# A change to a kernel

A Trainium2 kernel in Tile. Each change is traced through the code before it is run; then its result is given, and at the end why.

## The inputs

From the reference program:

~~~python
D_MODEL = 1024
BATCH = 1
SEQ = 2048
DEPTH = 1
GLA_HEADS = 4
GLA_DK = 64
GLA_DV = 128
GLA_QK_WIDTH = GLA_HEADS * GLA_DK
GLA_WIDTH = GLA_HEADS * GLA_DV
GATE_RANK = 16
GATE_NORMALIZER = 16.0
CHUNK = 64
CONV_WIDTH = D_MODEL // 2
CONV_GROUPS = 8
CONV_K = 3
MIX_WIDTH = GLA_WIDTH + CONV_WIDTH
D_FF = int(math.ceil(8 * D_MODEL / 3 / 256) * 256)
NORM_EPS = 1e-6
COL_Q = GLA_QK_WIDTH
COL_K = GLA_QK_WIDTH
COL_V = GLA_WIDTH
COL_G = GLA_WIDTH
COL_A = GATE_RANK
COL_CB = CONV_WIDTH
COL_CC = CONV_WIDTH
COL_CH = CONV_WIDTH
IN_COLS = COL_Q + COL_K + COL_V + COL_G + COL_A + COL_CB + COL_CC + COL_CH
kernel_name = "hymba_gla_shortconv_block"
_drawn_inputs = setup_inputs
def setup_inputs(seed: int = 0) -> dict:
    key = jax.random.key(seed)
    ks = jax.random.split(key, 16)
    f32 = jnp.float32
    n = lambda k, shape, scale: (jax.random.normal(k, shape, f32) * scale)
    return {
        "x": n(ks[0], (BATCH, SEQ, D_MODEL), 1.0),
        "norm1_g": 1.0 + n(ks[1], (DEPTH, D_MODEL), 0.02),
        "w_in": n(ks[2], (DEPTH, D_MODEL, IN_COLS), D_MODEL ** -0.5),
        "w_gate_up": n(ks[3], (DEPTH, GATE_RANK, GLA_QK_WIDTH), GATE_RANK ** -0.5),
        "b_gate": n(ks[4], (DEPTH, GLA_QK_WIDTH), 0.01),
        "gla_norm_g": 1.0 + n(ks[5], (DEPTH, GLA_DV), 0.02),
        "conv_w": n(ks[6], (DEPTH, CONV_K, CONV_WIDTH), CONV_K ** -0.5),
        "w_out": n(ks[7], (DEPTH, MIX_WIDTH, D_MODEL), MIX_WIDTH ** -0.5),
        "norm2_g": 1.0 + n(ks[8], (DEPTH, D_MODEL), 0.02),
        "w_ffn_gate": n(ks[9], (DEPTH, D_MODEL, D_FF), D_MODEL ** -0.5),
        "w_ffn_up": n(ks[10], (DEPTH, D_MODEL, D_FF), D_MODEL ** -0.5),
        "w_ffn_down": n(ks[11], (DEPTH, D_FF, D_MODEL), D_FF ** -0.5),
        "norm_f_g": 1.0 + n(ks[12], (D_MODEL,), 0.02),
    }
def setup_inputs(seed=0):
    import zlib
    import numpy as np
    out = dict(_drawn_inputs(seed))
    spreads = {}
    factors = {'b_gate': 8.0, 'gla_norm_g': 6.834, 'norm2_g': 4.98, 'norm_f_g': 2.887}
    for name, (base, spread) in spreads.items():
        noise = np.random.default_rng([zlib.crc32(name.encode()), seed]).standard_normal(out[name].shape)
        drawn = base * np.exp(spread * noise) if base else spread * noise
        out[name] = __import__('jax').numpy.asarray(drawn.astype(out[name].dtype))
    for name, factor in factors.items():
        out[name] = (out[name] * factor).astype(out[name].dtype)
    return out
~~~

## The kernel

This version passes the check below.

~~~python
from contextlib import ExitStack
from itertools import chain
import concourse.bass as bass
import concourse.tile as tile
from concourse import mybir
from concourse._compat import with_exitstack
from concourse.masks import make_identity
F32 = mybir.dt.float32
F32R = mybir.dt.float32r
U32 = mybir.dt.uint32
AF = mybir.ActivationFunctionType
ALU = mybir.AluOpType
PSUM = bass.MemoryType.PSUM
DRAM = bass.MemoryType.DRAM
P = 128
D = 1024
SEQ = 2048
PB = 512
NB = SEQ // PB
KD = D // P
PT = PB // P
HEADS = 4
DFF = 2816
NF = DFF // P
EPS = 1e-6
PRODUCTS = [
    ("A11", "B11"), ("S2", "T2"), ("S1", "T1"), ("S3", "T3"),
    ("A12", "B21"), ("A22", "T4"), ("S4", "B22"),
]
C_G1, C_G2, C_GF, C_BG, C_GN, C_CW = 0, 8, 16, 24, 26, 27
N_SMALL = 39
@with_exitstack
def tile_hymba_block(ctx, tc, x, xt, win, wa, wgu, wout, wffn, wdown, wdown_first, small, out):
    nc = tc.nc
    act, dve, pool, pe = nc.scalar, nc.vector, nc.gpsimd, nc.tensor
    def pool_of(name, bufs, **kw):
        return ctx.enter_context(tc.tile_pool(name=name, bufs=bufs, **kw))
    const = pool_of("const", 1)
    opp = pool_of("opp", 28)
    rawp = pool_of("rawp", 2)
    wqp = pool_of("wqp", 4)
    tp = pool_of("tp", 9)
    bx = pool_of("bx", 11)
    tiny = pool_of("tiny", 2)
    ps = pool_of("ps", 8, space=PSUM)
    dram = pool_of("dram", 1, space=DRAM)
    ident = const.tile([P, P], F32, name="ident")
    make_identity(nc, ident)
    ones = const.tile([P, P], F32, name="ones")
    dve.memset(ones[:], 1.0)
    mask = const.tile([P, 2, P], F32, name="mask")
    dve.memset(mask[:], 1.0)
    pool.affine_select(
        out=mask[:], in_=mask[:], compare_op=ALU.is_ge, fill=0.0, base=0,
        pattern=[[0, 2], [1, P]], channel_multiplier=-1,
    )
    one_t = ones[:, 0:1]
    sml = const.tile([P, N_SMALL], F32, name="sml")
    nc.sync.dma_start(sml[:], small)
    wgu_sb = const.tile([P, 256], F32, name="wgu_sb")
    wa_sb = const.tile([P, KD, 32], F32, name="wa_sb")
    scores = const.tile([P, HEADS, P], F32, name="scores")
    dve.memset(scores[:], 0.0)
    carry = const.tile([P, HEADS, P], F32, name="carry")
    dve.memset(carry[:], 0.0)
    state = [const.tile([P, P], F32, name=f"state{i}") for i in range(2)]
    halo = const.tile([P, 4, 2], F32, name="halo")
    dve.memset(halo[:], 0.0)
    def scratch(name, n):
        return [
            [dram.tile([P, PB], F32, name=f"{name}{b}_{i}") for i in range(n)] for b in range(NB)
        ]
    s_kq, s_d, s_v, s_g = scratch("sk", 4), scratch("sd", 2), scratch("sv", 4), scratch("sg", 4)
    s_mix, s_x1 = scratch("sm", 4), scratch("sx", KD)
    s_act = [
        [
            {n: dram.tile([P, PB], F32, name=f"sa{half}_{m}_{n}") for _, n in PRODUCTS}
            for m in range(NF // 2)
        ]
        for half in range(2)
    ]
    s_gla = [dram.tile([P, HEADS, PB], F32, name=f"sgla{b}") for b in range(NB)]
    s_rb = [dram.tile([P, PB], F32, name=f"srb{b}") for b in range(NB)]
    def col(c):
        return sml[:, c : c + 1]
    def bank(name="mm"):
        return ps.tile([P, PB], F32, name=name, tag="mm")
    def tt(name):
        return tp.tile([P, PB], F32, name=name, tag="t")
    def bt(name, shape=(P, PB)):
        return bx.tile(list(shape), F32, name=name, tag="b")
    def load(dst, src):
        return nc.sync.dma_start(dst, src)
    def store(dst, src):
        nc.scalar.dma_start(dst, src)
    last_hi = []
    def split(src, hi, lo):
        last_hi[:] = [act.activation(hi, src, AF.Copy)]
        return dve.tensor_tensor(lo, src, hi.bitcast(F32), ALU.subtract)
    def rsqrt(y, v, l, y0):
        act.activation(l, v, AF.Ln)
        act.activation(y0, l, AF.Exp, scale=-0.5)
        dve.tensor_tensor(l, y0, y0, ALU.mult)
        dve.scalar_tensor_tensor(l, l, -0.5, v, ALU.mult, ALU.mult)
        dve.scalar_tensor_tensor(y, l, 1.5, y0, ALU.add, ALU.mult)
    def column_rstd(ssq, n):
        tot = bank("tot")
        pe.matmul(tot[:], ones[:], ssq[:], start=True, stop=True)
        finish_rstd(ssq, tot, n)
        return ssq
    def finish_rstd(v, tot, n):
        l, y0 = bt("l"), bt("y0")
        dve.tensor_scalar(v[:], tot[:], 1.0 / n, EPS, ALU.mult, ALU.add)
        rsqrt(v[:], v[:], l[:], y0[:])
    background = []
    pace = [0]
    def step():
        while background:
            try:
                next(background[0])
                return
            except StopIteration:
                background.pop(0)
    def tick():
        pace[0] += 1
        if pace[0] % 2 == 0:
            step()
    def drain_background(until=lambda: False):
        while background and not until():
            step()
    def split_op(src):
        o = opp.tile([P, 2, PB], F32R, name="op", tag="op")
        split(src, o[:, 0, :], o[:, 1, :])
        return o
    def no_operands():
        return {b: [] for _, b in PRODUCTS}
    def build(quad, ops):
        def put(n, src):
            ops[n].append(split_op(src[:]))
        for k in range(4):
            b11 = quad(k, 0)
            put("B11", b11)
            b12 = quad(k, 1)
            t1 = bt("t1")
            pool.tensor_tensor(t1[:], b12[:], b11[:], ALU.subtract)
            put("T1", t1)
            b21 = quad(k + 4, 0)
            put("B21", b21)
            b22 = quad(k + 4, 1)
            pool.tensor_tensor(t1[:], b22[:], t1[:], ALU.subtract)
            put("T2", t1)
            pool.tensor_tensor(b12[:], b22[:], b12[:], ALU.subtract)
            put("T3", b12)
            pool.tensor_tensor(t1[:], t1[:], b21[:], ALU.subtract)
            put("T4", t1)
            put("B22", b22)
            yield
    def build_first(quad, w, later):
        ops = {b: [] for _, b in PRODUCTS}
        h, o = {}, {}
        quarters = ("A11", "A12"), ("A21", "A22")
        los = []
        for j in range(2):
            for r in range(2):
                o[r, j] = bank()
            for k in range(KD):
                with ExitStack() as stack:
                    if len(los) > 1:
                        stack.enter_context(tc.issue_after(los[-2].ins))
                    h[k, j] = quad(k, j)
                x = opp.tile([P, 2, PB], F32R, name="op", tag="op")
                los.append(split(h[k, j][:], x[:, 0, :], x[:, 1, :]))
                if (j, k) == (0, 3):
                    rbs[1] = column_rstd(later, D)
                name = ("B11", "B12")[j] if k < 4 else ("B21", "B22")[j]
                ops.setdefault(name, []).append(x)
                c = slice(k % 4 * P, (k % 4 + 1) * P)
                for r in range(2):
                    q = w[quarters[r][k // 4]]
                    pe.matmul(o[r, j][:], q[:, 0, c], x[:, 0, :], start=k == 0, stop=False)
                    pe.matmul(o[r, j][:], q[:, 0, c], x[:, 1, :], start=False, stop=False)
                    pe.matmul(o[r, j][:], q[:, 1, c], x[:, 0, :], start=False, stop=k == KD - 1)
        for k in range(4):
            t1 = bt("t1")
            b11, b12, b21, b22 = h[k, 0], h[k, 1], h[k + 4, 0], h[k + 4, 1]
            for n, y, a, b in (
                ("T1", t1, b12, b11), ("T2", t1, b22, t1), ("T3", b12, b22, b12), ("T4", t1, t1, b21)
            ):
                pool.tensor_tensor(y[:], a[:], b[:], ALU.subtract)
                ops[n].append(split_op(y[:]))
        return ops, [(r, j, o[r, j], True) for j in range(2) for r in range(2)]
    def weight_quarter(src):
        n = src.shape[-1]
        h = wqp.tile([P, 2, PB], F32R, name="wq", tag="wq")[:, :, 0:n]
        split(src, h[:, 0, :], h[:, 1, :])
        return h
    def raw_weights(src):
        n = src.shape[-1]
        raw = rawp.tile([P, 4 * PB], F32, name="raw", tag="raw")[:, 0 : 4 * n]
        raw = raw.rearrange("p (a n) -> p a n", a=4)
        load(raw, src)
        return raw
    def unit_weights(src):
        raw = raw_weights(src)
        n = src.shape[-1]
        a11, a12, a22, a21 = [raw[:, i, :] for i in range(4)]
        s1 = rawp.tile([P, PB], F32, name="s1", tag="s1", bufs=1)[:, 0:n]
        w = {"A11": weight_quarter(a11)}
        pool.tensor_tensor(s1, a21, a22, ALU.add)
        pool.tensor_tensor(a21, a11, a21, ALU.subtract)
        pool.tensor_tensor(a11, s1, a11, ALU.subtract)
        w["S2"] = weight_quarter(a11)
        w["S1"] = weight_quarter(s1)
        w["S3"] = weight_quarter(a21)
        w["A12"] = weight_quarter(a12)
        w["A22"] = weight_quarter(a22)
        pool.tensor_tensor(a12, a12, a11, ALU.subtract)
        w["S4"] = weight_quarter(a12)
        return w
    def product_step(o, w, op, k, first):
        n = len(op)
        c = slice(k * P, (k + 1) * P)
        wh, wl = w[:, 0, c], w[:, 1, c]
        xh, xl = op[k][:, 0, :], op[k][:, 1, :]
        pe.matmul(o[:], wh, xh, start=first and k == 0, stop=False, skip_group_check=True)
        pe.matmul(o[:], wh, xl, start=False, stop=False, skip_group_check=True)
        pe.matmul(o[:], wl, xh, start=False, stop=k == n - 1, skip_group_check=True)
    def unit(src, ops, wide=()):
        w = unit_weights(src)
        o = [None] * 7
        def mul(i, bank_of=None):
            if i in wide:
                return
            o[i] = bank() if bank_of is None else o[bank_of]
            n, m = PRODUCTS[i]
            for k in range(len(ops[m])):
                product_step(o[i], w[n], ops[m], k, bank_of is None)
            tick()
        for i in wide:
            o[i] = bank()
        for k in range(4 if wide else 0):
            for i in wide:
                n, m = PRODUCTS[i]
                product_step(o[i], w[n], ops[m], k, True)
            step()
        mul(0)
        p1 = tt("p1")
        act.activation(p1[:], o[0][:], AF.Copy)
        mul(1)
        u2 = tt("u2")
        dve.tensor_tensor(u2[:], o[1][:], p1[:], ALU.add)
        mul(2)
        if wide:
            mul(3)
            dve.tensor_tensor(p1[:], u2[:], o[3][:], ALU.add)
        else:
            mul(3, 1)
            dve.tensor_tensor(p1[:], o[1][:], p1[:], ALU.add)
        c22 = tt("c22")
        dve.tensor_tensor(c22[:], o[2][:], p1[:], ALU.add)
        if wide:
            dve.tensor_tensor(u2[:], u2[:], o[2][:], ALU.add)
            mul(4)
            c11 = tt("c11")
            act.activation(c11[:], o[0][:], AF.Copy)
            dve.tensor_tensor(c11[:], o[4][:], c11[:], ALU.add)
        else:
            mul(4, 0)
            c11 = o[0]
        mul(5)
        dve.tensor_tensor(p1[:], p1[:], o[5][:], ALU.subtract)
        mul(6, None if wide else 2)
        dve.tensor_tensor(u2[:], u2[:], o[6 if wide else 2][:], ALU.add)
        return [(0, 0, c11, not wide), (1, 1, c22, False), (1, 0, p1, False), (0, 1, u2, False)]
    def settled(c, in_psum):
        if not in_psum:
            return c
        s = tt("c11")
        act.activation(s[:], c[:], AF.Copy)
        return s
    def silu(c, in_psum):
        s = tt("sg") if in_psum else c
        act.activation(s[:], c[:], AF.Silu)
        return s
    rbs = {}
    def row_stats(b):
        ssq = tiny.tile([P, PT, 2], F32, name="ssq", tag="ssq")
        for t in range(PT):
            for e in range(2):
                xn = bt("xn")
                r0 = b * PB + t * P
                load(xn[:], x[r0 : r0 + P, e * PB : (e + 1) * PB])
                act.activation(xn[:], xn[:], AF.Square, accum_out=ssq[:, t, e : e + 1])
            yield
        v, l, y0 = [tiny.tile([P, PT], F32, name=n, tag=n) for n in ("msq", "rl", "ry")]
        dve.tensor_tensor(v[:], ssq[:, :, 0], ssq[:, :, 1], ALU.add)
        dve.tensor_scalar(v[:], v[:], 1.0 / D, EPS, ALU.mult, ALU.add)
        rsqrt(v[:], v[:], l[:], y0[:])
        rb_ps = bank("rb_ps")
        for t in range(PT):
            rep = tiny.tile([P, P], F32, name="rep", tag="rep")
            dve.tensor_copy(rep[:], v[:, t : t + 1].to_broadcast([P, P]))
            pe.transpose(rb_ps[:, t * P : (t + 1) * P], rep[:], ident[:])
        rb = bt("rb2")
        act.activation(rb[:], rb_ps[:], AF.Copy)
        store(s_rb[b][:], rb[:])
    raws, first_weights, last_load = {}, {}, []
    def first_stats():
        for j in range(2):
            for k in range(KD):
                h = bt("h") if j else tt("h")
                raws[j, k] = h
                last_load[:] = [load(h[:], xt[j, :, k, :])]
            if j == 0:
                raw = raw_weights(win[0])
        ssq = [tiny.tile([P, PB], F32, name="rb2", tag="rb") for _ in range(2)]
        for j in range(2):
            for k in range(KD):
                if k == 0:
                    act.activation(ssq[j][:], raws[j, k][:], AF.Square)
                else:
                    q = opp.tile([P, 2, PB], F32, name="q", tag="op")
                    act.activation(q[:, 0, :], raws[j, k][:], AF.Square)
                    add = pool if j else dve
                    add.tensor_tensor(ssq[j][:], ssq[j][:], q[:, 0, :], ALU.add)
            if j == 0:
                rbs[0] = column_rstd(ssq[0], D)
                for n, i in (("A11", 0), ("A21", 3), ("A12", 1), ("A22", 2)):
                    first_weights[n] = weight_quarter(raw[:, i, :])
        return ssq[1]
    def scaled(src, g, rb, h=None):
        if h is None:
            h = bt("h")
            load(h[:], src)
        dve.scalar_tensor_tensor(h[:], h[:], g, rb[:], ALU.mult, ALU.mult)
        return h
    def build_h(half, later):
        a = [bank("a_ps") for _ in range(2)]
        for j in range(2):
            b = 2 * half + j
            if half:
                rbs[b] = tiny.tile([P, PB], F32, name="rb2", tag="rb")
                load(rbs[b][:], s_rb[b][:])
        def quad(k, j):
            h = scaled(
                xt[2 * half + j, :, k, :], col(C_G1 + k), rbs[2 * half + j],
                raws.get((2 * half + j, k)),
            )
            p0 = 32 * (k % 4)
            pe.matmul(
                a[j][p0 : p0 + 32, :], wa_sb[:, k, :], h[:], start=k < 4, stop=k >= 4,
                tile_position=(0, p0), skip_group_check=True,
            )
            return h
        first = None
        if half == 0:
            ops, first = build_first(quad, first_weights, later)
        else:
            ops = no_operands()
            for _ in build(quad, ops):
                pass
        a_sb = [bt("a_sb") for _ in range(2)]
        for j in range(2):
            act.activation(a_sb[j][:], a[j][:], AF.Copy)
            background.append(forget_gate(2 * half + j, a_sb[j]))
        return ops, first
    def forget_gate(b, a_sb):
        em, dn, el = [
            tiny.tile([P, 2, PT], F32, name=n, tag=n, bufs=4) for n in ("em", "dn", "el")
        ]
        for i in range(2):
            z = bank("z")
            pe.matmul(z[:], wgu_sb[:, i * P : (i + 1) * P], a_sb[:], start=True, stop=True)
            bg = col(C_BG + i)
            t1, t2 = bt("g1"), bt("g2")
            act.activation(t1[:], z[:], AF.Abs, bias=bg)
            dve.tensor_scalar(t2[:], z[:], bg, 0.0, ALU.add, ALU.min)
            act.activation(t1[:], t1[:], AF.Exp, scale=-1.0)
            act.activation(t1[:], t1[:], AF.Ln, bias=one_t)
            dve.tensor_tensor(t2[:], t2[:], t1[:], ALU.subtract)
            for t in range(PT):
                s = slice(t * P, (t + 1) * P)
                dve.tensor_tensor_scan(t1[:, s], ones[:], t2[:, s], 0.0, ALU.mult, ALU.add)
            bs = t1.rearrange("p (a b) -> p a b", b=P)
            dd = t2.rearrange("p (a b) -> p a b", b=P)
            act.activation(em[:, i, :], bs[:, :, 63], AF.Exp, scale=1.0 / 16.0)
            dve.tensor_tensor(dd, bs, bs[:, :, 63:64].to_broadcast([P, PT, P]), ALU.subtract)
            act.activation(el[:, i, :], dd[:, :, P - 1], AF.Exp, scale=1.0 / 16.0)
            dve.tensor_tensor(dn[:, i, :], em[:, i, :], el[:, i, :], ALU.mult)
            store(s_d[b][i][:], t2[:])
            yield
        decays[b] = em, dn, el
    def in_proj(half, ops, first):
        def units():
            for u in range(12):
                with ExitStack() as stack:
                    if half == 0 and u == 1:
                        stack.enter_context(tc.issue_after(last_load[0].ins))
                    yield first if u == 0 and first else unit(win[u], ops)
        units = units()
        for dst, i0 in ((s_kq, 0), (s_kq, 2), (s_v, 0), (s_v, 2)):
            for r, j, c, p in next(units):
                store(dst[2 * half + j][i0 + r][:], settled(c, p)[:])
        for i0 in (0, 2):
            for r, j, c, p in next(units):
                store(s_g[2 * half + j][i0 + r][:], silu(c, p)[:])
        background.append(gla_half(half))
        for i0 in (0, 2):
            cc = {(r, j): settled(c, p) for r, j, c, p in next(units)}
            ch = {(r, j): c for r, j, c, _ in next(units)}
            for r in range(2):
                i = i0 + r
                for j in range(2):
                    s = tp.tile([P, PB + 2], F32, name="u", tag="t")
                    dve.tensor_tensor(s[:, 2:], ch[r, j][:], cc[r, j][:], ALU.mult)
                    dve.tensor_copy(s[:, 0:2], halo[:, i, :])
                    dve.tensor_copy(halo[:, i, :], s[:, PB : PB + 2])
                    y = cc[r, j]
                    dve.tensor_scalar(y[:], s[:, 0:PB], col(C_CW + i), None, ALU.mult)
                    for n in (1, 2):
                        dve.scalar_tensor_tensor(
                            y[:], s[:, n : n + PB], col(C_CW + 4 * n + i), y[:], ALU.mult, ALU.add
                        )
            for r, j, c, _ in next(units):
                y = cc[r, j]
                dve.tensor_tensor(y[:], c[:], y[:], ALU.mult)
                store(s_mix[2 * half + j][i0 + r][:], y[:])
    def gla_half(half):
        chunks = [(b, t) for b in (2 * half, 2 * half + 1) for t in range(PT)]
        nxt = gla_load(*chunks[0])
        for n, (b, t) in enumerate(chunks):
            cur = nxt
            s = gla_scores(b, t, *cur)
            yield
            if n + 1 < len(chunks):
                nxt = gla_load(*chunks[n + 1])
            o = gla_outputs(b, t, *s)
            yield
            gla_finish(b, t, *o)
            done.add((b, t))
            yield
    decays = {}
    done = set()
    def gla_load(b, t):
        s = slice(t * P, (t + 1) * P)
        kq, e, vt, g = [bt(n, (P, 4, P)) for n in ("kq", "ee", "vt", "gt")]
        for dst, src in ((kq, s_kq[b]), (e[:, 2:4, :], s_d[b]), (vt, s_v[b]), (g, s_g[b])):
            for i, r in enumerate(src):
                load(dst[:, i, :], r[:, s])
        act.activation(e[:, 0:2, :], e[:, 2:4, :], AF.Exp, scale=-1.0 / 16.0)
        act.activation(e[:, 2:4, :], e[:, 2:4, :], AF.Exp, scale=1.0 / 16.0)
        dve.tensor_tensor(kq[:, 0:2, :], kq[:, 0:2, :], e[:, 0:2, :], ALU.mult)
        dve.scalar_tensor_tensor(
            kq[:, 2:4, :], kq[:, 2:4, :], 0.125, e[:, 2:4, :], ALU.mult, ALU.mult
        )
        return kq, e, vt, g
    def gla_scores(b, t, kq, kt, v, g):
        sc = [ps.tile([P, 2, P], F32, name="sc", tag="mm") for _ in range(2)]
        for i in range(2):
            for e in range(2):
                r = slice(64 * e, 64 * e + 64)
                pe.matmul(sc[e][:, i, :], kq[r, i, :], kq[r, 2 + i, :], start=True, stop=True)
        smv = scores.rearrange("p (i e) c -> p e i c", e=2)
        for e in range(2):
            dve.copy_predicated(smv[:, e], mask[:].bitcast(U32), sc[e][:])
        kt_ps = ps.tile([P, 2, P], F32, name="kt_ps", tag="mm")
        for i in range(2):
            pe.transpose(kt_ps[:, i, :], kq[:, i, :], ident[:])
        v_ps = ps.tile([P, HEADS, P], F32, name="v_ps", tag="mm")
        for h in range(HEADS):
            pe.transpose(v_ps[:, h, :], v[:, h, :], ident[:])
        act.activation(kt[:, 0:2, :], kt_ps[:], AF.Copy)
        act.activation(v[:], v_ps[:], AF.Copy)
        if b or t:
            em = decays[b][0]
            for h in range(HEADS):
                i, r = h // 2, slice(64 * (h % 2), 64 * (h % 2) + 64)
                act.activation(carry[r, h, :], state[i][r, :], AF.Copy, scale=em[r, i, t : t + 1])
        return kq, kt, v, g
    def gla_outputs(b, t, kq, kt, v, g):
        first = b == 0 and t == 0
        _, dn, el = decays[b]
        o = ps.tile([P, HEADS, P], F32, name="o_ps", tag="mm")
        for h in range(HEADS):
            pe.matmul(o[:, h, :], v[:, h, :], scores[:, h, :], start=True, stop=first)
            if not first:
                pe.matmul(o[:, h, :], carry[:, h, :], kq[:, 2 + h // 2, :], start=False, stop=True)
        if b < NB - 1 or t < PT - 1:
            kv = ps.tile([P, 2, P], F32, name="kv", tag="mm")
            for i in range(2):
                for e in range(2):
                    pe.matmul(
                        kv[64 * e : 64 * e + 64, i, :], kt[:, i, 64 * e : 64 * e + 64],
                        v[:, 2 * i + e, :], start=True, stop=True,
                    )
            for i in range(2):
                last = el[:, i, t : t + 1]
                if first:
                    dve.tensor_scalar(state[i][:], kv[:, i, :], last, None, ALU.mult)
                else:
                    kvs = tiny.tile([P, P], F32, name="kvs", tag="kvs")
                    dve.tensor_scalar(kvs[:], kv[:, i, :], last, None, ALU.mult)
                    dve.scalar_tensor_tensor(
                        state[i][:], state[i][:], dn[:, i, t : t + 1], kvs[:], ALU.mult, ALU.add
                    )
        o2 = o.rearrange("p h c -> p (h c)")
        osb, sq = bt("osb"), bt("sq")
        act.activation(osb[:], o2, AF.Copy)
        act.activation(sq[:], o2, AF.Square)
        return osb, sq, g
    def gla_finish(b, t, osb, sq, g):
        rs = column_rstd(sq, P)
        dve.scalar_tensor_tensor(osb[:], osb[:], col(C_GN), rs[:], ALU.mult, ALU.mult)
        ov = osb.rearrange("p (h c) -> p h c", c=P)
        dve.tensor_tensor(ov, ov, g[:], ALU.mult)
        store(s_gla[b][:, :, t * P : (t + 1) * P], ov)
    def plain_weights(src, n):
        raw = rawp.tile([P, 4, PB], F32, name="raw", tag="raw")
        load(raw[:, 0:n, :], src)
        for i in range(n):
            h = weight_quarter(raw[:, i, :])
            for k in range(4):
                yield h[:, 0, k * P : (k + 1) * P], h[:, 1, k * P : (k + 1) * P]
    def sum_squares(ssq, y, first):
        if first:
            act.activation(ssq[:], y, AF.Square)
        else:
            q = tt("q")
            act.activation(q[:], y, AF.Square)
            pool.tensor_tensor(ssq[:], ssq[:], q[:], ALU.add)
    def build_mix(half):
        ops = []
        for k in range(KD):
            pair = []
            for j in range(2):
                b = 2 * half + j
                m = bt("m")
                load(m[:], s_gla[b][:, k, :] if k < HEADS else s_mix[b][k - HEADS][:])
                pair.append(split_op(m[:]))
            ops.append(pair)
        return ops
    def rb_later(ssq, b):
        yield
        rb = column_rstd(ssq, D)
        store(s_rb[b][:], rb[:])
        yield
    def out_proj(half, ops):
        ssq = [tiny.tile([P, PB], F32, name=f"ssx{j}", tag=f"ssx{j}", bufs=1) for j in range(2)]
        ws = chain.from_iterable(plain_weights(wout[u], 4) for u in range(4))
        for d0 in range(0, KD, 2):
            o = {(e, j): bank() for e in range(2) for j in range(2)}
            for k in range(KD):
                for e in range(2):
                    wh, wl = next(ws)
                    for j in range(2):
                        m = ops[k][j]
                        pe.matmul(o[e, j][:], wh, m[:, 0, :], start=k == 0, stop=False)
                        pe.matmul(o[e, j][:], wh, m[:, 1, :], start=False, stop=False)
                    for j in range(2):
                        pe.matmul(
                            o[e, j][:], wl, ops[k][j][:, 0, :], start=False, stop=k == KD - 1
                        )
                tick()
            for e in range(2):
                for j in range(2):
                    b, dt = 2 * half + j, d0 + e
                    y = tt("y")
                    load(y[:], xt[b, :, dt, :])
                    dve.tensor_tensor(y[:], y[:], o[e, j][:], ALU.add)
                    store(s_x1[b][dt][:], y[:])
                    sum_squares(ssq[j], y[:], dt == 0)
        for j in range(2):
            background.append(rb_later(ssq[j], 2 * half + j))
    def build_h2(half):
        rb = []
        for j in range(2):
            r = tiny.tile([P, PB], F32, name="rb2", tag="rb")
            load(r[:], s_rb[2 * half + j][:])
            rb.append(r)
        ops = no_operands()
        steps = build(lambda k, j: scaled(s_x1[2 * half + j][k][:], col(C_G2 + k), rb[j]), ops)
        for k, _ in enumerate(steps):
            if k == 2:
                drain_background()
        return ops
    def ffn_up(half, ops):
        for m in range(NF // 2):
            us = unit(wffn[2 * m], ops, range(7) if m == 0 else ())
            sg = {(r, j): silu(c, p) for r, j, c, p in us}
            for r, j, c, _ in unit(wffn[2 * m + 1], ops):
                s = sg[r, j]
                dve.tensor_tensor(s[:], c[:], s[:], ALU.mult)
            b11, b12, b21, b22 = [sg[r, j] for r in range(2) for j in range(2)]
            t1, t2, t3, t4 = [bt(n) for n in ("t1", "t2", "t3", "t4")]
            dst = s_act[half][m]
            for n, y in (("B11", b11), ("B21", b21), ("B22", b22)):
                store(dst[n][:], y[:])
            for y, p, q in ((t1, b12, b11), (t2, b22, t1), (t3, b22, b12), (t4, t2, b21)):
                pool.tensor_tensor(y[:], p[:], q[:], ALU.subtract)
            background.append(store_later(dst, zip(("T1", "T2", "T3", "T4"), (t1, t2, t3, t4))))
    def store_later(dst, values):
        for n, y in values:
            yield
            with tc.issue_after(last_hi[0].ins):
                store(dst[n][:], y[:])
    def build_act(half, ms):
        ops = {n: [] for _, n in PRODUCTS}
        for _, n in PRODUCTS:
            for m in ms:
                a = bt("av")
                load(a[:], s_act[half][m][n][:])
                ops[n].append(split_op(a[:]))
        return ops
    def ffn_down(half):
        ssq = [tiny.tile([P, PB], F32, name=f"ssx{j}", tag=f"ssx{j}", bufs=1) for j in range(2)]
        y = {}
        for u, m0 in enumerate((0, 2, 5, 8)):
            ms = range(m0, m0 + (3 if u else 2))
            last = u == 3
            if last:
                drain_background()
            ops = build_act(half, ms)
            if u == 0:
                for d in range(KD):
                    pair = opp.tile([P, 2, PB], F32, name="y", tag="op") if d < KD - 1 else None
                    for j in range(2):
                        y[d, j] = bt("y")[:] if pair is None else pair[:, j, :]
                        load(y[d, j], s_x1[2 * half + j][d][:])
            for d0 in range(0, KD, 2):
                src = wdown[4 * u - 4 + d0 // 2] if u else wdown_first[d0 // 2]
                for r, j, c, p in unit(src, ops):
                    yy = y[d0 + r, j]
                    (pool if (r, j) == (1, 1) else dve).tensor_tensor(yy, c[:], yy, ALU.add)
                    if last:
                        sum_squares(ssq[j], yy, d0 == 0 and r == j)
        def finish():
            yield
            rb = [column_rstd(ssq[j], D) for j in range(2)]
            yield
            for d in range(KD):
                for j in range(2):
                    yy = y[d, j]
                    dve.scalar_tensor_tensor(yy, yy, col(C_GF + d), rb[j][:], ALU.mult, ALU.mult)
                    store(out[2 * half + j, :, d, :], yy)
        background.append(finish())
    act.preload_act_table_set("natural_log_exp_and_others")
    later = first_stats()
    load(wa_sb[:], wa)
    load(wgu_sb[:], wgu)
    for half in range(2):
        ops, first = build_h(half, later)
        if half == 0:
            background.extend([row_stats(2), row_stats(3)])
        in_proj(half, ops, first)
    for half in range(2):
        drain_background(lambda: (2 * half + 1, PT - 1) in done)
        out_proj(half, build_mix(half))
    for half in range(2):
        ffn_up(half, build_h2(half))
        ffn_down(half)
    drain_background()
_INS = ["x", "xt", "win", "wa", "wgu", "wout", "wffn", "wdown", "wdown_first", "small"]
_OUTS = [((NB, P, KD, PB), "float32")]
def _layout(i):
    import numpy as np
    c = np.ascontiguousarray
    x = np.asarray(i["x"])[0]
    w = np.asarray(i["w_in"])[0]
    q, k, v, g, a = 0, 256, 512, 1024, 1536
    cb, cc, ch = 1552, 2064, 2576
    def tiles(m, c0):
        return m[:, c0 : c0 + P].reshape(-1, P, P)
    def unit(m, c0, c1):
        t0, t1 = tiles(m, c0), tiles(m, c1)
        quads = [t0[:4], t0[4:], t1[4:], t1[:4]]
        return np.stack(quads).transpose(2, 0, 1, 3).reshape(P, 4, PB)
    win = [unit(w, s, s + P) for s in (k, q, v, v + 256, g, g + 256)]
    for i0 in (0, 256):
        win += [unit(w, s + i0, s + i0 + P) for s in (cc, ch, cb)]
    wa = np.zeros((P, KD, 32), w.dtype)
    wa[:, :, :16] = w[:, a : a + 16].reshape(KD, P, 16).transpose(1, 0, 2)
    wgu = np.zeros((4, 32, 256), w.dtype)
    wgu[:, :16] = np.asarray(i["w_gate_up"])[0]
    wg, wu = np.asarray(i["w_ffn_gate"])[0], np.asarray(i["w_ffn_up"])[0]
    ff = []
    for m in range(NF // 2):
        ff += [unit(s, 2 * m * P, (2 * m + 1) * P) for s in (wg, wu)]
    def stream(m, n, group):
        t = np.stack([tiles(m, d * P) for d in range(KD)])
        t = t.reshape(KD // group, group, -1, P, P).transpose(0, 2, 1, 3, 4).reshape(n, 16, P, P)
        return t.transpose(0, 2, 1, 3).reshape(n, P, 4, PB)
    wd = np.asarray(i["w_ffn_down"])[0]
    def down(m0, n):
        us = []
        for d0 in range(0, KD, 2):
            t0, t1 = [tiles(wd, (d0 + e) * P)[2 * m0 : 2 * (m0 + n)] for e in range(2)]
            us.append(np.stack([t0[0::2], t0[1::2], t1[1::2], t1[0::2]]))
        return np.stack(us).transpose(0, 3, 1, 2, 4).reshape(-1, P, 4, n * P)
    small = np.concatenate(
        [
            np.asarray(i["norm1_g"])[0].reshape(8, P),
            np.asarray(i["norm2_g"])[0].reshape(8, P),
            np.asarray(i["norm_f_g"]).reshape(8, P),
            np.asarray(i["b_gate"])[0].reshape(2, P),
            np.asarray(i["gla_norm_g"])[0].reshape(1, P),
            np.asarray(i["conv_w"])[0].reshape(12, P),
        ]
    ).T
    return {
        "x": c(x),
        "xt": c(x.reshape(NB, PB, KD, P).transpose(0, 3, 2, 1)),
        "win": c(np.stack(win)),
        "wa": wa,
        "wgu": wgu.reshape(P, 256),
        "wout": c(stream(np.asarray(i["w_out"])[0], 4, 2)),
        "wffn": c(np.stack(ff)),
        "wdown": c(np.concatenate([down(m0, 3) for m0 in (2, 5, 8)])),
        "wdown_first": c(down(0, 2)),
        "small": c(small),
    }
def kernel(**inputs):
    import numpy as _np
    import concourse.bacc as _bacc
    import concourse.tile as _tile
    from concourse import mybir as _mybir
    from concourse.bass_utils import run_bass_kernel_spmd as _run
    nc = _bacc.Bacc("TRN2", target_bir_lowering=False, num_devices=1)
    given = _layout(inputs)
    arrays, args = {}, []
    for name in _INS:
        a = given[name]
        arrays[f"in_{name}_dram"] = a
        args.append(
            nc.dram_tensor(
                f"in_{name}_dram", a.shape, _mybir.dt.from_np(a.dtype), kind="ExternalInput"
            ).ap()
        )
    for i, (shape, dtype) in enumerate(_OUTS):
        dt = _mybir.dt.from_np(_np.dtype(dtype))
        args.append(nc.dram_tensor(f"out_{i}_dram", shape, dt, kind="ExternalOutput").ap())
    with _tile.TileContext(nc, schedule_with_timeline_sim=True) as tc:
        tile_hymba_block(tc, *args)
    r = _run(nc, [arrays], core_ids=[0])
    o = r.results[0]["out_0_dram"]
    return o.transpose(0, 3, 2, 1).reshape(1, SEQ, D)
~~~

## The check

Each version is built for the chip and then run in the instruction-level simulator with its race detector on. The run must end, and the outputs must be finite and agree with the reference within bounds. A version can fail by a data race, a semaphore race, a deadlock, NaN or inf, wrong values, a read of memory that it has not written, or a refusal by the build. The simulator fills memory that was never written with NaN and refuses most reads of bytes that still belong to an earlier tile. Tile gives a tile its slot at its first write; tiles of one tag take their slots in the order in which the code first writes them, while other ready work may be reordered; a deadlock over slots is found when the kernel is built.

## Change 1, to the kernel above

~~~diff
--- before.py
+++ after.py
@@ -22,6 +22,8 @@
 HEADS = 4
 DFF = 2816
 NF = DFF // P
+GROUPS = (0, 2, 5, 8)
+LAST_GROUP = GROUPS[-1]
 EPS = 1e-6
 PRODUCTS = [
     ("A11", "B11"), ("S2", "T2"), ("S1", "T1"), ("S3", "T3"),
@@ -74,7 +76,10 @@
     s_mix, s_x1 = scratch("sm", 4), scratch("sx", KD)
     s_act = [
         [
-            {n: dram.tile([P, PB], F32, name=f"sa{half}_{m}_{n}") for _, n in PRODUCTS}
+            {
+                n: dram.tile([P, PB], F32, name=f"sa{half}_{m}_{n}")
+                for n in ("B11", "B12", "B21", "B22", "T1", "T2", "T3", "T4")
+            }
             for m in range(NF // 2)
         ]
         for half in range(2)
@@ -134,27 +139,39 @@
         return o
     def no_operands():
         return {b: [] for _, b in PRODUCTS}
-    def build(quad, ops):
+    def build(quad, ops, split_first=False):
         def put(n, src):
             ops[n].append(split_op(src[:]))
-        for k in range(4):
-            b11 = quad(k, 0)
-            put("B11", b11)
-            b12 = quad(k, 1)
-            t1 = bt("t1")
-            pool.tensor_tensor(t1[:], b12[:], b11[:], ALU.subtract)
-            put("T1", t1)
-            b21 = quad(k + 4, 0)
-            put("B21", b21)
+        def finish(k, t1, b12):
             b22 = quad(k + 4, 1)
             pool.tensor_tensor(t1[:], b22[:], t1[:], ALU.subtract)
             put("T2", t1)
             pool.tensor_tensor(b12[:], b22[:], b12[:], ALU.subtract)
             put("T3", b12)
+            b21 = quad(k + 4, 0)
+            put("B21", b21)
             pool.tensor_tensor(t1[:], t1[:], b21[:], ALU.subtract)
             put("T4", t1)
             put("B22", b22)
-            yield
+        if split_first:
+            t1, b12 = [], []
+            for k in range(4):
+                t1.append(quad(k, 0))
+                put("B11", t1[k])
+            for k in range(4):
+                b12.append(quad(k, 1))
+                pool.tensor_tensor(t1[k][:], b12[k][:], t1[k][:], ALU.subtract)
+                put("T1", t1[k])
+            for k in range(4):
+                finish(k, t1[k], b12[k])
+            return
+        for k in range(4):
+            b11, b12 = quad(k, 0), quad(k, 1)
+            t1 = bt("t1")
+            put("B11", b11)
+            pool.tensor_tensor(t1[:], b12[:], b11[:], ALU.subtract)
+            put("T1", t1)
+            finish(k, t1, b12)
     def build_first(quad, w, later):
         ops = {b: [] for _, b in PRODUCTS}
         h, o = {}, {}
@@ -357,8 +374,7 @@
             ops, first = build_first(quad, first_weights, later)
         else:
             ops = no_operands()
-            for _ in build(quad, ops):
-                pass
+            build(quad, ops)
         a_sb = [bt("a_sb") for _ in range(2)]
         for j in range(2):
             act.activation(a_sb[j][:], a[j][:], AF.Copy)
@@ -540,7 +556,8 @@
             ops.append(pair)
         return ops
     def rb_later(ssq, b):
-        yield
+        for _ in range(4):
+            yield
         rb = column_rstd(ssq, D)
         store(s_rb[b][:], rb[:])
         yield
@@ -578,10 +595,7 @@
             load(r[:], s_rb[2 * half + j][:])
             rb.append(r)
         ops = no_operands()
-        steps = build(lambda k, j: scaled(s_x1[2 * half + j][k][:], col(C_G2 + k), rb[j]), ops)
-        for k, _ in enumerate(steps):
-            if k == 2:
-                drain_background()
+        build(lambda k, j: scaled(s_x1[2 * half + j][k][:], col(C_G2 + k), rb[j]), ops, True)
         return ops
     def ffn_up(half, ops):
         for m in range(NF // 2):
@@ -593,56 +607,105 @@
             b11, b12, b21, b22 = [sg[r, j] for r in range(2) for j in range(2)]
             t1, t2, t3, t4 = [bt(n) for n in ("t1", "t2", "t3", "t4")]
             dst = s_act[half][m]
-            for n, y in (("B11", b11), ("B21", b21), ("B22", b22)):
-                store(dst[n][:], y[:])
+            for n, y in (("B11", b11), ("B21", b21), ("B22", b22), ("B12", b12)):
+                if n != "B12" or half == 1 and m >= LAST_GROUP:
+                    store(dst[n][:], y[:])
             for y, p, q in ((t1, b12, b11), (t2, b22, t1), (t3, b22, b12), (t4, t2, b21)):
                 pool.tensor_tensor(y[:], p[:], q[:], ALU.subtract)
-            background.append(store_later(dst, zip(("T1", "T2", "T3", "T4"), (t1, t2, t3, t4))))
+            background.insert(0, store_later(dst, zip(("T1", "T2", "T3", "T4"), (t1, t2, t3, t4))))
     def store_later(dst, values):
         for n, y in values:
             yield
             with tc.issue_after(last_hi[0].ins):
                 store(dst[n][:], y[:])
-    def build_act(half, ms):
-        ops = {n: [] for _, n in PRODUCTS}
-        for _, n in PRODUCTS:
-            for m in ms:
-                a = bt("av")
-                load(a[:], s_act[half][m][n][:])
-                ops[n].append(split_op(a[:]))
-        return ops
+    def act_op(half, m, n):
+        a = bt("av")
+        load(a[:], s_act[half][m][n][:])
+        return split_op(a[:])
     def ffn_down(half):
-        ssq = [tiny.tile([P, PB], F32, name=f"ssx{j}", tag=f"ssx{j}", bufs=1) for j in range(2)]
         y = {}
-        for u, m0 in enumerate((0, 2, 5, 8)):
+        for u, m0 in enumerate(GROUPS):
             ms = range(m0, m0 + (3 if u else 2))
-            last = u == 3
+            last = m0 == LAST_GROUP
             if last:
                 drain_background()
-            ops = build_act(half, ms)
+            ops = {n: [act_op(half, m, n) for m in ms] for _, n in PRODUCTS}
             if u == 0:
                 for d in range(KD):
                     pair = opp.tile([P, 2, PB], F32, name="y", tag="op") if d < KD - 1 else None
                     for j in range(2):
                         y[d, j] = bt("y")[:] if pair is None else pair[:, j, :]
                         load(y[d, j], s_x1[2 * half + j][d][:])
+            if last and half:
+                ssq = [
+                    tiny.tile([P, PB], F32, name=f"ssx{j}", tag=f"ssx{j}", bufs=1) for j in range(2)
+                ]
             for d0 in range(0, KD, 2):
                 src = wdown[4 * u - 4 + d0 // 2] if u else wdown_first[d0 // 2]
+                if last and half and d0 == KD - 2:
+                    last_unit(src, ops, [act_op(half, m, "B12") for m in ms], y, ssq)
+                    break
                 for r, j, c, p in unit(src, ops):
                     yy = y[d0 + r, j]
-                    (pool if (r, j) == (1, 1) else dve).tensor_tensor(yy, c[:], yy, ALU.add)
-                    if last:
+                    eng = dve if p or last and half and r != j else pool
+                    eng.tensor_tensor(yy, c[:], yy, ALU.add)
+                    if last and half:
                         sum_squares(ssq[j], yy, d0 == 0 and r == j)
-        def finish():
+                    elif last:
+                        store(s_x1[2 * half + j][d0 + r][:], yy)
+        if half == 0:
+            background.append(finish_later(half))
+    def finish_later(half):
+        for j in range(2):
+            ssq = tiny.tile([P, PB], F32, name="ssx0", tag="ssx0", bufs=1)
+            for d in range(KD):
+                y = bt("y")
+                load(y[:], s_x1[2 * half + j][d][:])
+                yield
+                sum_squares(ssq, y[:], d == 0)
             yield
-            rb = [column_rstd(ssq[j], D) for j in range(2)]
-            yield
+            rb = column_rstd(ssq, D)
             for d in range(KD):
-                for j in range(2):
-                    yy = y[d, j]
-                    dve.scalar_tensor_tensor(yy, yy, col(C_GF + d), rb[j][:], ALU.mult, ALU.mult)
-                    store(out[2 * half + j, :, d, :], yy)
-        background.append(finish())
+                y = bt("y")
+                load(y[:], s_x1[2 * half + j][d][:])
+                yield
+                dve.scalar_tensor_tensor(y[:], y[:], col(C_GF + d), rb[:], ALU.mult, ALU.mult)
+                store(out[2 * half + j, :, d, :], y[:])
+    def last_unit(src, ops, b12, y, ssq):
+        raw = raw_weights(src)
+        w = [weight_quarter(raw[:, i, :]) for i in range(4)]
+        rows = ((w[0], w[1]), (w[3], w[2]))
+        columns = (ops["B11"], ops["B21"]), (b12, ops["B22"])
+        act.preload_act_table_set("natural_log_exp_and_others")
+        tots = []
+        for j in range(2):
+            qs = [ssq[j]]
+            for r in range(2):
+                o = bank()
+                for i in range(2):
+                    for k in range(len(b12)):
+                        product_step(o, rows[r][i], columns[j][i], k, i == 0)
+                yy = y[KD - 2 + r, j]
+                dve.tensor_tensor(yy, o[:], yy, ALU.add)
+                q = tt("q")
+                act.activation(q[:], yy, AF.Square)
+                qs.append(q)
+            tots.append(qs)
+        for j, qs in enumerate(tots):
+            tot = bank("tot")
+            for i, q in enumerate(qs):
+                pe.matmul(tot[:], ones[:], q[:], start=i == 0, stop=i == len(qs) - 1)
+            finish_rstd(qs[0], tot, D)
+            for d in range(KD):
+                yy = y[d, j]
+                if d % 3 == 2:
+                    act.activation(yy, yy, AF.Copy, scale=col(C_GF + d))
+                    pool.tensor_tensor(yy, yy, qs[0][:], ALU.mult)
+                else:
+                    dve.scalar_tensor_tensor(
+                        yy, yy, col(C_GF + d), qs[0][:], ALU.mult, ALU.mult
+                    )
+                load(out[2 + j, :, d, :], yy)
     act.preload_act_table_set("natural_log_exp_and_others")
     later = first_stats()
     load(wa_sb[:], wa)
~~~

### Trace

1. Hunks in order.
 - `GROUPS`, `LAST_GROUP`: constants, last group m = 8..10.
 - `s_act`: adds a `B12` DRAM tile per m and half.
 - `build`: no longer a generator, B21 taken after B22; `split_first` keeps `t1[0..3]`, `b12[0..3]` in tag "b" (11 slots).
 - `build_h`: plain call.
 - `rb_later`: four yields instead of one; holds `ssx0`/`ssx1` (bufs=1).
 - `build_h2`: drain removed, `split_first` on.
 - `ffn_up`: stores `B12` for half 1, m >= 8; `store_later` goes in at position 0.
 - `ffn_down`: `ssq` only in the last group of half 1; half 0 stores to `s_x1`; pool/dve choice changes.
 - `finish_later`: half 0's final norm from `s_x1`, tag `ssx0`.
 - `last_unit`: plain product, banks "mm", `wq`, "op", "t"; output through `load(out[2 + j, ...])`.

2. `build` algebra. T1 = B12−B11, T2 = B22−T1, T3 = B22−B12, T4 = T2−B21, as before. In `split_first`, `put("B11", t1[k])` precedes `pool.tensor_tensor(t1[k][:], b12[k][:], t1[k][:], ...)`, so the in-place overwrite is a tracked WAR. `finish` takes b21 after T3, and nothing earlier needs it. Values hold.

3. Tag "b" under `split_first`. Eight tiles are live, then b22 (9) and b21 (10) for k=0; t1[0], b12[0], b22, b21 die before k=1. Peak 10 of 11. Does anything else hold a slot? At half 0, `rb_later(2)` and `(3)` have not reached `bt("l")`. At half 1, `finish_later` is appended but not stepped, and `y[7, j]` ends at its `s_x1` stores. Nothing is held. Without `split_first`, the peak is b11, b12, t1 = 3 (the old order reached 4), so a suspended `gla_half` with 7 tiles still fits.

4. `build_h` matmuls into `a[j]`: `start=k < 4`, in quadrant 32*(k%4). Order per quadrant is k, then k+4. The Trainium skill's PSUM page states that groups in different quadrants of a bank are independent, so moving B21 after B22 (other j, other bank) changes nothing.

5. `rb_later` against out_proj(1). At its start the background is `gla_half(1)`, if at its final yield, then rb_later(0), (1). d0=0 makes 8 ticks, 4 steps, all used by rb_later(0)'s four yields. Then `sum_squares(ssq[0], y[:], dt == 0)` writes the new `ssx0` while the old one's `column_rstd` is not yet emitted (step 5, at d0=2, k=1). Old code emitted both rstds by step 4. Is this a slot cycle?

6. Following step 5. The new Square waits for old `ssx0`, whose last users are the `tot` matmul, `finish_rstd` and the store. `tot` needs a "mm" slot after the four d0=2 banks. Those use the other four slots, and the d0=0 banks free through `dve.tensor_tensor(y, y, o)`, which does not touch `ssq`. The "t" tiles for d0=0 are y, y, y, q, y, q: six of nine, so all four adds run. `l`, `y0` have free "b" slots. The rb_later(0) work is ready and may be placed ahead of the blocked Square.

7. rb_later(1) computes at step 10, d0=4, k=3. Held until then for j=1: y01, q11, q21, q31, four of nine "t" slots. The d0=2 y and j=0 q tiles rotate through the other five, d0=2 banks empty, and `tot` gets a slot after the d0=4 banks. No cycle; values are protected because the new tile's slot waits on all old accessors. Ten of out_proj(1)'s 16 steps are used, so s_rb[0] and s_rb[1] are written before build_h2(0) loads them.

8. s_rb[2], s_rb[3]. ffn_up(0)'s wide unit makes four steps, exactly rb_later(2)'s yields, so no ninth bank is sought while seven wide banks are open. Step 5 falls in wffn[1]. `store_later` takes the front: one yield, three stores that yield again, then T4 and StopIteration, after which `step` runs the next generator. Seven steps per m leave about three for rb_later(3). Both finish long before build_h2(1).

9. `store_later` versus loads. Groups 0–1, 2–4, 5–7 read m at least three behind the last; the final group sits behind `drain_background()`. Every T is emitted before its load.

10. `finish_later`. Its s_x1 data come from the half-0 last-group stores, over all d, r, j. Both j use `ssx0`, j=1 after j=0's last read. In ffn_up(1) the wide steps only load and square; `tot` comes at step 9. "t": 4 gate tiles + 3 + one q = 8 of 9. The drain before `ssq` in ffn_down(1) ends its `ssx0` use. It writes out[0] and out[1].

11. Engine choice: `eng = dve if p or last and half and r != j else pool`. Only (0,0) carries p=True (PSUM), so it goes to dve. c22, p1, u2 are SBUF tiles: legal for pool. First writes of `ssq[j]` are (0,0) and (1,1), ahead of (1,0) and (0,1).

12. `last_unit`. Raw order is A11, A12, A22, A21; rows (w0,w1), (w3,w2) are right, and columns (B11,B21), (B12,B22) match. B12 for m 8..10 of half 1 is stored in ffn_up before `act_op` loads it. "op": 9 B + 7 y + 3 new = 19 live of 28, the 12 T tiles having died at d0=4. `wq`: four of four. `product_step` starts only at i=0, k=0, and the i=1 matmuls accumulate with start False in the same bank: a single group.

13. Norm tail: ssq covers d=0..5, the two q add d=6,7, and three matmuls sum into `tot`. `finish_rstd` overwrites qs[0] after they read it. The every-third-d path is Copy times column on act, then pool multiply, both in SBUF. `load(out[2 + j...], yy)` is a plain store on the sync queue. All four output blocks are written once. `preload_act_table_set` already opens the kernel; its later placement is left to the builder.

14. Weighing: the riskiest access is the new `ssx0` write emitted before the old tile's last readers (step 5). It closes because `tot`, l and y0 depend on nothing that waits for that write, and bank evacuation bypasses `ssq`. A builder that does not look past a blocked Square would give a deadlock. Nothing else found; the forecast is a pass.

Verdict before the run: it passes the check (chance of passing: 80 in 100).

### Result

The version passed the check.

## Why change 1 passed

A near version deadlocked:

~~~text
DeadlockException: Deadlock detected!
Tile raw_3589 (needed by I-3590, InstDMACopy from kernel.py::98) is waiting for a slot of tag 'raw' (without tag= or offset=, a tile's tag is its name) of pool 'rawp' (bufs=2); all of that tag's slots are held by raw_3190, raw_3401.
Tile h_3074 (needed by I-3075, InstDMACopy from kernel.py::98) is waiting for a slot of tag 'b' of pool 'bx' (bufs=11); all of that tag's slots are held by ee_2908, gt_2910, h_3022, h_3029, h_3036, h_3043, h_3050, h_3058, h_3066, kq_2907, vt_2909.
[cut]
~~~

From that version to this one:

~~~diff
--- before.py
+++ after.py
@@ -140,26 +140,37 @@
     def no_operands():
         return {b: [] for _, b in PRODUCTS}
-    def build(quad, ops):
+    def build(quad, ops, split_first=False):
         def put(n, src):
             ops[n].append(split_op(src[:]))
-        t1, b12 = [], []
-        for k in range(4):
-            t1.append(quad(k, 0))
-            put("B11", t1[k])
-        for k in range(4):
-            b12.append(quad(k, 1))
-            pool.tensor_tensor(t1[k][:], b12[k][:], t1[k][:], ALU.subtract)
-            put("T1", t1[k])
-        for k in range(4):
+        def finish(k, t1, b12):
             b22 = quad(k + 4, 1)
-            pool.tensor_tensor(t1[k][:], b22[:], t1[k][:], ALU.subtract)
-            put("T2", t1[k])
-            pool.tensor_tensor(b12[k][:], b22[:], b12[k][:], ALU.subtract)
-            put("T3", b12[k])
+            pool.tensor_tensor(t1[:], b22[:], t1[:], ALU.subtract)
+            put("T2", t1)
+            pool.tensor_tensor(b12[:], b22[:], b12[:], ALU.subtract)
+            put("T3", b12)
             b21 = quad(k + 4, 0)
             put("B21", b21)
-            pool.tensor_tensor(t1[k][:], t1[k][:], b21[:], ALU.subtract)
-            put("T4", t1[k])
+            pool.tensor_tensor(t1[:], t1[:], b21[:], ALU.subtract)
+            put("T4", t1)
             put("B22", b22)
+        if split_first:
+            t1, b12 = [], []
+            for k in range(4):
+                t1.append(quad(k, 0))
+                put("B11", t1[k])
+            for k in range(4):
+                b12.append(quad(k, 1))
+                pool.tensor_tensor(t1[k][:], b12[k][:], t1[k][:], ALU.subtract)
+                put("T1", t1[k])
+            for k in range(4):
+                finish(k, t1[k], b12[k])
+            return
+        for k in range(4):
+            b11, b12 = quad(k, 0), quad(k, 1)
+            t1 = bt("t1")
+            put("B11", b11)
+            pool.tensor_tensor(t1[:], b12[:], b11[:], ALU.subtract)
+            put("T1", t1)
+            finish(k, t1, b12)
     def build_first(quad, w, later):
         ops = {b: [] for _, b in PRODUCTS}
@@ -585,5 +596,5 @@
             rb.append(r)
         ops = no_operands()
-        build(lambda k, j: scaled(s_x1[2 * half + j][k][:], col(C_G2 + k), rb[j]), ops)
+        build(lambda k, j: scaled(s_x1[2 * half + j][k][:], col(C_G2 + k), rb[j]), ops, True)
         return ops
     def ffn_up(half, ops):
~~~

Slots of tag `b` are the tight place. When `build_h(1)` runs, `gla_half(0)` is suspended in `background` and holds `kq`, `ee`, `vt` and `gt` of its 11.

The near version ran the split-first order in every `build`. That order needs eight `h` tiles before the first `b22`: four `t1`, kept until T4, and four `b12`, kept until T3. The message shows those four tiles plus seven `h` tiles filling all 11 slots while `h_3074`, the fourth `b12`, waits. The last readers of the gla tiles are emitted later, from `tick()` in `unit`. Those of `kq`, `ee` and `vt` write `mm` banks that come in code order after the bank of `mul(1)`, whose T2 operands wait behind `h_3074`; that of `gt` needs `osb`, a tile of tag `b` first written after the `h` tiles. The wait on `raw_3589` is likely downstream.

This version calls `build(quad, ops)` without the flag. Each k then needs three tiles at a time, so even the seven that `gla_half` can hold (`osb`, `sq`, `gt` and the next chunk's four) make 10.

Only `build_h2` passes `True`, and no suspended generator holds a `b` tile there: `gla_half` has finished, and `finish_later` has not been stepped. Its nine tiles fit. The deciding rule, that first writes within a tag follow code order and slots are finite, comes from the check's statement and the message.

On a chip. No chip run of this version is shown, and a pass in the simulator leaves that open.

The trace in hindsight. The forecast was right. Step 3 decided it, with "a suspended `gla_half` with 7 tiles still fits".

Step 3 is false in "Peak 10 of 11": `put("T3", b12)` ends `b12[0]` before b21 is loaded, so the peak is 9.

Step 5 is false in "(at d0=2, k=1)" and step 7 in "d0=4, k=3". The projections make 11 × 7 + 12 × 7 = 161 ticks, an odd count, so steps fall on k=0, 2, 4, 6, giving k=0 and k=2.

Step 10 is false in "`tot` comes at step 9": eight loads yield, then one more `yield`, so it is the generator's step 10.

The pass settles the doubt over `ssx0` in step 14 for this build.

To carry over. When a helper is reordered to keep more tiles of a shared tag alive, count its peak separately at each call site, adding the tiles that suspended generators hold there.
